# A change to a kernel

A Trainium2 kernel in Tile for eight cores. Each change is traced through the code before it is run; then its result is given, and at the end why.

## The inputs

From the reference program:

~~~python
D_MODEL = 1024
BATCH = 1
SEQ = 512
DEPTH = 1
CHUNK = 64
N_MEM = 256
RWKV_WIDTH = D_MODEL // 2
RWKV_HEAD = 64
RWKV_HEADS = RWKV_WIDTH // RWKV_HEAD
LORA_W = 32
LORA_A = 32
LORA_G = 96
LNX_EPS = 64e-5
SWA_WIDTH = D_MODEL - RWKV_WIDTH
SWA_HEAD = 64
SWA_Q_HEADS = SWA_WIDTH // SWA_HEAD
SWA_KV_HEADS = 2
SWA_REP = SWA_Q_HEADS // SWA_KV_HEADS
WINDOW = 128
WIN_CHUNKS = WINDOW // CHUNK
WIN = WIN_CHUNKS * CHUNK
N_BUCKETS = 32
MAX_DISTANCE = 128
MEM_HEADS = 4
MEM_HEAD = D_MODEL // MEM_HEADS
N_KEYS = 128
N_EXPERTS = N_KEYS * N_KEYS
PEER_HEADS = 8
PEER_TOPK = 16
PEER_DKEY = 256
PEER_HALF = PEER_DKEY // 2
PEER_BLOCK = 128
RMS_EPS = 1e-6
NEG_INF = -1e30
RWKV_SPLITS = (RWKV_WIDTH, RWKV_WIDTH, RWKV_WIDTH, LORA_W, LORA_A, LORA_G)
RWKV_COLS = sum(RWKV_SPLITS)
SWA_Q_COLS = SWA_Q_HEADS * SWA_HEAD
SWA_KV_COLS = SWA_KV_HEADS * SWA_HEAD
SWA_COLS = SWA_Q_COLS + 2 * SWA_KV_COLS
IN_COLS = RWKV_COLS + SWA_COLS
~~~

The reference program's inputs, by name, type and shape, before any split over the cores:

~~~text
x: bfloat16 [1, 512, 1024]
mem: bfloat16 [1, 256, 1024]
g_mix: bfloat16 [1, 1024]
w_in: bfloat16 [1, 1024, 2464]
mu_shift: bfloat16 [1, 1696]
w0: bfloat16 [1, 512]
w_up: bfloat16 [1, 32, 512]
a0: bfloat16 [1, 512]
a_up: bfloat16 [1, 32, 512]
g_up: bfloat16 [1, 96, 512]
k_k: bfloat16 [1, 512]
k_a: bfloat16 [1, 512]
r_k: bfloat16 [1, 8, 64]
lnx_w: bfloat16 [1, 512]
lnx_b: bfloat16 [1, 512]
sinks: bfloat16 [1, 8]
rel_bias: bfloat16 [32, 8]
w_out: bfloat16 [1, 1024, 1024]
g_mem: bfloat16 [1, 1024]
g_memkv: bfloat16 [1, 1024]
w_mq: bfloat16 [1, 1024, 1024]
w_mkv: bfloat16 [1, 1024, 2048]
w_mo: bfloat16 [1, 1024, 1024]
g_ffn: bfloat16 [1, 1024]
w_pq: bfloat16 [1, 1024, 2048]
sub_keys: bfloat16 [1, 8, 2, 128, 128]
expert_u: bfloat16 [1, 16384, 1024]
expert_v: bfloat16 [1, 16384, 1024]
g_final: bfloat16 [1024]
~~~

## The kernel

This version passes the check below. Parts that the changes do not touch are left out, as marked.

~~~python
import math
import ml_dtypes
import numpy as np
import concourse.bass as bass
from concourse import mybir
from concourse.kernels.custom_comms.mesh import (
    tile_mesh_allgather_device,
    tile_mesh_alltoall_device,
    tile_mesh_reducescatter_device,
)
DT = mybir.dt
BF, F, FR, I32 = DT.bfloat16, DT.float32, DT.float32r, DT.int32
OP = mybir.AluOpType
AF = mybir.ActivationFunctionType
AX = mybir.AxisListType
RG = [list(range(8))]
CORES = ("core_a", "core_b", "hbm")
CW = math.exp(-0.5)
BLOCKS = [(0, 1, 16), (1, 1, 8), (2, 2, 5), (4, 4, 3), (8, 8, 1)]
NC_ = sum(na * nb for _, na, nb in BLOCKS)
def input_shard_spec():
    c = CORES
    return {
        "w0": (None, c), "a0": (None, c), "k_k": (None, c), "k_a": (None, c),
        "lnx_w": (None, c), "lnx_b": (None, c), "r_k": (None, c, None),
        "w_up": (None, None, c), "a_up": (None, None, c), "g_up": (None, None, c),
        "sinks": (None, c), "rel_bias": (None, c),
        "expert_u": (None, c, None), "expert_v": (None, c, None),
    }
def _bucket(rel):
    half, max_exact = 16, 8
    n = abs(rel)
    if n < max_exact:
        b = n
    else:
        nf = np.float32(max(n, 1))
        v = np.log(nf / np.float32(max_exact)) / np.float32(math.log(128 / max_exact))
        b = min(max_exact + int(np.float32(v * np.float32(half - max_exact))), half - 1)
    return (half if rel > 0 else 0) + b
def _consts():
    i = np.arange(128)
    p, q = i[:, None], i[None, :]
    cols, off = [], {}
    def add(name, a):
        off[name] = (sum(c.shape[1] for c in cols), a.shape[1])
        cols.append(np.asarray(a, np.float32))
    add("mS", p < q)
    add("mI", p <= q)
    add("l1", (p == q + 1) & (p % 2 == 1))
    add("l1T", (q == p + 1) & (q % 2 == 1))
    for n in (2, 4, 8, 16, 32, 64):
        add(f"lv{n}", (p // n == q // n + 1) & ((p // n) % 2 == 1))
    add("iota", np.broadcast_to(q, (128, 128)))
    add("BD", p // 64 == q // 64)
    add("iota16", np.broadcast_to(np.arange(16)[None], (128, 16)))
    add("scan", np.broadcast_to((np.arange(256) % 128 != 0)[None], (128, 256)))
    add("J", p + q == 127)
# ... lines 58 to 75 left out
    add("pos", np.broadcast_to(pos, (128, NC_)))
    return np.concatenate(cols, 1), off
def kernel(tc, ins, outs, dbg=None):
    nc = tc.nc
    V, S, G, T, SY = nc.vector, nc.scalar, nc.gpsimd, nc.tensor, nc.sync
    def left(name):
        return tc.alloc_tile_pool(name=name, bufs=1, side="left", reuse_waits="tile")
    def right(name):
        return tc.alloc_tile_pool(name=name, bufs=1, side="right", reuse_waits="tile")
    def dump(name, ap):
        if dbg and name in dbg:
            SY.dma_start(out=dbg[name], in_=ap)
    pidS = SY.partition_id()
    PA = left("PA")
    PU = left("PU")
    PW = left("PW")
    R1 = right("R1")
    PP = tc.alloc_tile_pool(name="PP", bufs=1, space=bass.MemoryType.PSUM)
    def ps(shape, dt=F):
        return PP.tile(shape, dt, name="ps", tag="ps", bufs=4)
    def pb(shape, dt=F):
        return PP.tile(shape, dt, name="bg", tag="bg", bufs=2)
    def pc_(shape, dt=F):
        return PP.tile(shape, dt, name="cg", tag="cg", bufs=2)
    def pa(shape, dt, name):
        return PA.tile(shape, dt, name=name)
    def r1(shape, dt, name, tag=None, bufs=1):
        if tag is None:
            return R1.tile(shape, dt, name=name)
        return R1.tile(shape, dt, name=name, tag=tag, bufs=bufs)
    mhalf = pa([128, 8], F, "mhalf")
    G.memset(mhalf[:], -0.5)
    onesF = pa([128, 128], F, "onesF")
    V.memset(onesF[:], 1.0)
    onesR = pa([128, 128], FR, "onesR")
    V.tensor_copy(onesR[:], onesF[:])
    cblob, coff = _consts()
    ncol = cblob.shape[1]
    iddram = nc.inline_tensor(np.eye(128, dtype=ml_dtypes.bfloat16), name="kident")
    cdram = nc.inline_tensor(cblob.astype(ml_dtypes.bfloat16), name="kconst")
    idt = pa([128, 128], BF, "idt")
    SY.dma_start(out=idt[:], in_=iddram[:, :])
    identB = idt[:]
    x = ins["x"][0].rearrange("(n p) d -> n p d", p=128)
    xt = [PW.tile([128, 1024], BF, name=f"xt{n}", tag=f"Q{n}") for n in range(4)]
    for n in range(4):
        SY.dma_start(out=xt[n][:], in_=x[n])
    pstA = r1([32, 128], BF, "pstA")
    pstB = r1([7, 128], BF, "pstB")
    pstM = r1([4, 128], BF, "pstM")
    pstF = r1([8, 128], BF, "pstF")
    def put(eng, dst, row, lo, ap, n):
        f = ap.shape[0]
        src = ap.rearrange("(o f) -> o f", o=1).unsqueeze(1).to_broadcast([1, n, f])
        eng.dma_start(out=dst[row:row + 1, lo:lo + n * f].rearrange("o (h f) -> o h f", h=n), in_=src)
    mu = ins["mu_shift"][0]
    pidG = G.partition_id()
    put(G, pstM, 2, 0, mu[1600:1696], 1)
    put(G, pstM, 2, 96, mu[1536:1568], 1)
    put(G, pstM, 3, 0, mu[1568:1600], 4)
    put(G, pstM, 0, 0, mu[bass.ds(pidG * 64, 64)], 1)
    put(G, pstM, 0, 64, mu[bass.ds(pidG * 64 + 512, 64)], 1)
    put(G, pstM, 1, 0, mu[bass.ds(pidG * 64 + 1024, 64)], 2)
    lup = r1([128, 2, 64], BF, "lup")
    SY.dma_start(out=pstA[0:8, :], in_=ins["g_mix"][0].rearrange("(k p) -> k p", p=128))
    wst = PW.tile([128, 8, 544], BF, name="wst", tag="Qw")
    win = ins["w_in"][0]
    wi = win.rearrange("(k p) n -> p k n", p=128)
    SY.dma_start(out=wst[:, :, 0:160], in_=wi[:, :, 1536:1696])
    for j in (1, 0, 2):
        SY.dma_start(out=wst[:, :, 160 + 64 * j:224 + 64 * j], in_=wi[:, :, bass.ds(pidS * 64 + 512 * j, 64)])
    SY.dma_start(out=wst[:, :, 352:416], in_=wi[:, :, bass.ds(pidS * 64 + 1696, 64)])
    for j in range(2):
        SY.dma_start(out=wst[:, :, 416 + 64 * j:480 + 64 * j], in_=wi[:, :, bass.ds((pidS // 4) * 64 + 2208 + 128 * j, 64)])
    relb = r1([32, 1], BF, "relb")
    SY.dma_start(out=relb[:], in_=ins["rel_bias"][:, :])
    snk = r1([128, 1], BF, "snk")
    SY.dma_start(out=snk[:], in_=ins["sinks"][0:1, 0:1].to_broadcast([128, 1]))
    cst = pa([128, ncol], BF, "cst")
    SY.dma_start(out=cst[:], in_=cdram[:, :])
    for j, nm in enumerate(["g_mem", "g_memkv", "g_ffn"]):
        SY.dma_start(out=pstA[8 * j + 8:8 * j + 16, :], in_=ins[nm][0].rearrange("(k p) -> k p", p=128))
    SY.dma_start(out=pstF[:], in_=ins["g_final"].rearrange("(k p) -> k p", p=128))
    def C(name, lo=0, hi=None):
        o, w = coff[name]
        return cst[:, o + lo:o + (w if hi is None else hi)]
    identF = pa([128, 128], F, "identF")
    sq = r1([128, 1024], BF, "sq")
    ss = pa([128, 8], F, "ss")
    rs = pa([128, 8], F, "rs")
    bst = r1([128, 2, 2, 6], F, "bst")
    bmv = r1([128, 2, 2], F, "bmv")
    dgh = r1([128, 4, 128], BF, "dgh", "t2")
    dgl = r1([128, 4, 128], BF, "dgl", "t3")
    gmix = pa([128, 8], F, "gmix")
    wr = PW.tile([128, 8, 544], FR, name="wr", tag="A2")
    hT = PW.tile([128, 8, 512], FR, name="hT", tag="A1")
    prm = pa([128, 12], F, "prm")
    omu = pa([128, 4], F, "omu")
    hw = pa([128, 2], F, "hw")
    oka = pa([128, 1], F, "oka")
    gns = pa([128, 32], F, "gns")
    lupr = r1([128, 2, 64], FR, "lupr")
    def PR(i):
        return prm[:, i:i + 1]
    def gv(j):
        return gns[:, 8 * j:8 * j + 8]
    def bcast_rows(cols, n, alloc, eng=None):
        pbr = alloc([128, n * 128])
        for j in range(n):
            dg = r1([128, 128], FR, "dg", "dg", 3)
            (eng or V).tensor_scalar(dg[:], identF[:], cols[:, j:j + 1], None, OP.mult)
            T.matmul(pbr[:, j * 128:(j + 1) * 128], onesR[:], dg[:], start=True, stop=True)
        return pbr
    def wscale(eng, dst, src, w):
        g3 = gmix[:].unsqueeze(2).to_broadcast([128, 8, w])
        eng.tensor_tensor(wr[:, :, dst:dst + w], wst[:, :, src:src + w], g3, OP.mult)
    def proj(lo, hi, alloc):
        p = alloc([hi - lo, 512])
        for k in range(8):
            T.matmul(p[:], wr[:, k, lo:hi], hT[:, k, :], start=(k == 0), stop=(k == 7))
        return p
    def keep(p, muc, name, tag):
        a = r1([128, 512], F, name, tag)
        S.activation(a[:], p[:], AF.Copy, scale=omu[:, muc:muc + 1])
        return a
    def shift_stacked(p, a, b, muc, name):
        o = r1([128, 256], F, name)
        pr = slice(b, b + 64)
        G.tensor_copy(o[0:64, 0:1], a[pr, 0:1])
        V.scalar_tensor_tensor(o[0:64, 1:256], p[pr, 0:255], PR(7 + muc)[pr], a[pr, 1:256], OP.mult, OP.add)
        V.scalar_tensor_tensor(o[64:128, :], p[pr, 255:511], PR(7 + muc)[pr], a[pr, 256:512], OP.mult, OP.add)
        return o
    def st(name, dt=F, tag=None):
        return r1([128, 256], dt, name, tag)
    def c2(ap):
        return ap.rearrange("p (c t) -> p c t", c=2)
    ET = mybir.EngineType
    with tc.manual_schedule(engines={ET.PE, ET.Activation, ET.DVE, ET.Pool}):
        V.tensor_copy(identF[:], identB)
        pwm = pb([128, 512])
        for j in range(20):
            T.matmul(pwm[:, 128 * (j % 4):128 * (j % 4) + 128], identB, identB, start=True, stop=True)
        def cols(c):
            G.tensor_tensor(rs[:, c], rs[:, c], mhalf[:, 0:2], OP.pow)
        for n in (0, 2, 3):
            S.activation(sq[:], xt[n][:], AF.Square, accum_out=ss[:, n:n + 1])
        for h in range(2):
            V.bn_stats(bst[:, 0, h, :], xt[1][:, h * 512:h * 512 + 512])
        V.bn_aggr(bmv[:, 0, :], bst[:, 0])
        V.tensor_scalar(bmv[:, 0, 1:2], bmv[:, 0, 1:2], 1e-6, None, OP.add)
        V.scalar_tensor_tensor(rs[:, 1:2], bmv[:, 0, 0:1], bmv[:, 0, 0:1], bmv[:, 0, 1:2], OP.mult, OP.add)
        V.tensor_scalar(rs[:, 0:1], ss[:, 0:1], 1.0 / 1024, 1e-6, OP.mult, OP.add)
        cols(slice(0, 2))
        for n in (2, 3):
            V.tensor_scalar(rs[:, n:n + 1], ss[:, n:n + 1], 1.0 / 1024, 1e-6, OP.mult, OP.add)
        cols(slice(2, 4))
        for row, nm in enumerate(("w0", "a0", "k_k", "k_a")):
            put(G, pstB, row, 0, ins[nm][0], 2)
        put(G, pstB, 4, 0, ins["r_k"][0, 0], 2)
        put(G, pstB, 5, 0, ins["lnx_w"][0], 2)
        put(G, pstB, 6, 0, ins["lnx_b"][0], 2)
        G.dma_start(out=lup[96:128, 0, :], in_=ins["w_up"][0])
        G.dma_start(out=lup[0:32, 0, :], in_=ins["a_up"][0])
        G.dma_start(out=lup[0:96, 1, :], in_=ins["g_up"][0])
        pa_ = pc_([128, 8], BF)
        T.transpose(pa_[:], pstA[0:8, :], identB[0:8, 0:8])
        V.tensor_copy(gmix[:], pa_[:])
        for j in range(56):
            T.matmul(pwm[:, 128 * (j % 4):128 * (j % 4) + 128], identB, identB, start=True, stop=True)
        for n in range(4):
            V.tensor_scalar(dgh[:, n, :], identB, rs[:, n:n + 1], None, OP.mult)
            V.scalar_tensor_tensor(dgl[:, n, :], identF[:], rs[:, n:n + 1], dgh[:, n, :], OP.mult, OP.subtract)
        wscale(G, 512, 32, 32)
        wscale(G, 256, 288, 64)
        for k in range(8):
            pt = ps([128, 512])
            for n in range(4):
                T.matmul(pt[:, n * 128:(n + 1) * 128], xt[n][:, k * 128:(k + 1) * 128], dgh[:, n, :], start=True, stop=False)
                T.matmul(pt[:, n * 128:(n + 1) * 128], xt[n][:, k * 128:(k + 1) * 128], dgl[:, n, :], start=False, stop=True)
            if k in (0, 2, 3, 4, 6):
                S.copy(hT[:, k, :], pt[:])
            else:
                V.tensor_copy(hT[:, k, :], pt[:])
            if k == 0:
                wscale(V, 0, 64, 96)
                wscale(V, 96, 0, 32)
            if k == 2:
                wscale(V, 128, 160, 128)
        G.tensor_copy(lupr[96:128, 0, :], lup[96:128, 0, :])
        G.tensor_copy(lupr[0:32, 0, :], lup[0:32, 0, :])
        G.tensor_copy(lupr[0:96, 1, :], lup[0:96, 1, :])
        wscale(G, 320, 480, 64)
        wscale(G, 384, 352, 128)
        pp_ = pc_([128, 12], BF)
        T.transpose(pp_[:, 8:12], pstM[:], identB[:4, :4])
        V.tensor_copy(prm[:, 7:11], pp_[:, 8:12])
        V.tensor_scalar(omu[:], prm[:, 7:11], -1.0, 1.0, OP.mult, OP.add)
        pp2_ = pc_([128, 8], BF)
        T.transpose(pp2_[:, 0:7], pstB[:], identB[:7, :7])
        V.tensor_copy(prm[:, 0:7], pp2_[:, 0:7])
        V.tensor_scalar(hw[:], prm[:, 0:2], 0.5, None, OP.mult)
        V.tensor_scalar(oka[:], PR(3), -1.0, 1.0, OP.mult, OP.add)
        pg = proj(0, 128, ps)
        gw = r1([128, 512], F, "gw", "t2")
        lor = r1([128, 512], FR, "lor", "t4")
        sg = r1([96, 512], F, "sg", "t5")
        S.activation(gw[:], pg[:], AF.Copy, scale=omu[:, 2:3])
        V.scalar_tensor_tensor(gw[:, 1:512], pg[:, 0:511], PR(9), gw[:, 1:512], OP.mult, OP.add)
        S.activation(lor[96:128, :], gw[96:128, :], AF.Tanh)
        prk = proj(128, 256, ps)
        ark = keep(prk, 0, "ark", "t0")
        S.activation(sg[:], gw[0:96, :], AF.Tanh, scale=0.5)
        k_ = shift_stacked(prk, ark, 64, 0, "k_")
        pad = proj(512, 544, pb)
        BDR = r1([128, 128], FR, "BDR")
        G.tensor_copy(BDR[:], C("BD"))
        pz = ps([64, 512])
        T.matmul(pz[:], lupr[96:128, 0, :], lor[96:128, :], start=True, stop=True)
        adr = r1([32, 512], FR, "adr", "t3")
        kkr, k2 = st("kkr", tag="u2"), st("k2", FR, tag="u3")
        S.activation(k2[:], k_[:], AF.Square, scale=PR(2))
        S.activation(adr[:], pad[:], AF.Copy, scale=omu[0:32, 3:4])
        V.tensor_scalar(kkr[:], k_[:], PR(2), None, OP.mult)
        V.scalar_tensor_tensor(adr[:, 1:512], pad[:, 0:511], PR(10)[0:32], adr[:, 1:512], OP.mult, OP.add)
        sw, av, gT = st("sw"), st("av"), st("gT")
        for th in range(2):
            S.activation(sw[64 * th:64 * th + 64, :], pz[:, 256 * th:256 * th + 256], AF.Tanh, bias=hw[0:64, 0:1], scale=0.5)
        pv = proj(256, 384, ps)
        pk = pc_([128, 2, 2])
        for cc in range(2):
            T.matmul(pk[:, cc, :], k2[:, cc * 128:cc * 128 + 128], BDR[:, 0:128:64], start=True, stop=True)
        rn = r1([128, 4], F, "rn")
        V.tensor_scalar(rn[:].rearrange("p (h c) -> p c h", h=2), pk[:], 1e-24, None, OP.max)
        G.tensor_tensor(rn[:], rn[:], mhalf[:, 0:4], OP.pow)
        paa = ps([64, 512])
        T.matmul(paa[:], lupr[0:32, 0, :], adr[:], start=True, stop=True)
        for th in range(2):
            S.activation(av[64 * th:64 * th + 64, :], paa[:, 256 * th:256 * th + 256], AF.Tanh, bias=hw[0:64, 1:2], scale=0.5)
        V.tensor_scalar(sw[:], sw[:], 0.5, 0.5, OP.mult, OP.add)
        pq = proj(384, 512, pb)
        L, Lm = st("L", tag="u0"), st("Lm", tag="u1")
        V.tensor_tensor_scan(L[:], C("scan"), sw[:], 0.0, OP.mult, OP.add)
        P, Pm, Pi = st("P"), st("Pm"), st("Pi")
        S.activation(P[:], L[:], AF.Exp, scale=-CW)
        S.activation(Pi[:], L[:], AF.Exp, scale=CW)
        V.tensor_tensor(Lm[:], L[:], sw[:], OP.subtract)
        S.activation(Pm[:], Lm[:], AF.Exp, scale=-CW)
        rnb = bcast_rows(rn, 4, pc_, G)
        r_ = shift_stacked(prk, ark, 0, 0, "r_")
        kk = st("kk", tag="u5")
        for th in range(2):
            o = slice(64 * th, 64 * th + 64)
            V.tensor_tensor(kk[o, :], kkr[o, :], rnb[o, 256 * th:256 * th + 256], OP.mult)
        V.tensor_scalar(av[:], av[:], 0.5, 0.5, OP.mult, OP.add)
        AR = r1([128, 2, 2, 128], FR, "AR", "t0")
        BT, KT = r1([128, 2, 128], FR, "BT"), r1([128, 2, 128], FR, "KT")
        ap_ = st("ap_", tag="sw_")
        V.tensor_tensor(ap_[:], av[:], Pi[:], OP.mult)
        V.tensor_tensor(AR[:, :, 1, :], c2(r_[:]), c2(P[:]), OP.mult)
        V.scalar_tensor_tensor(AR[:, :, 0, :], c2(kk[:]), -1.0, c2(Pm[:]), OP.mult, OP.mult)
        V.tensor_tensor(BT[:], c2(kk[:]), c2(ap_[:]), OP.mult)
        V.tensor_scalar(lor[0:96, :], sg[:], 0.5, 0.5, OP.mult, OP.add)
        km, tmp = st("km"), st("tmp", tag="u6")
        S.activation(tmp[:], av[:], AF.Identity, scale=PR(3), bias=oka[:])
        BTf, KTf = BT[:].bitcast(F), KT[:].bitcast(F)
    av_ = keep(pv, 1, "av_", "t1")
    v_ = shift_stacked(pv, av_, 0, 1, "v_")
    vsT = r1([64, 512], BF, "vsT")
    S.copy(vsT[:], pv[64:128, :])
    qT = r1([64, 512], BF, "qT")
    ksT = r1([64, 512], BF, "ksT")
    S.activation(qT[:], pq[0:64, :], AF.Copy, scale=0.125)
    S.copy(ksT[:], pq[64:128, :])
    pgt = pb([64, 512])
    T.matmul(pgt[:], lupr[0:96, 1, :], lor[0:96, :], start=True, stop=True)
    for th in range(2):
        S.copy(gT[64 * th:64 * th + 64, :], pgt[:, 256 * th:256 * th + 256])
    V.tensor_tensor(km[:], k_[:], tmp[:], OP.mult)
    V.tensor_tensor(KT[:], c2(km[:]), c2(Pi[:]), OP.mult)
    pg_ = pc_([128, 32], BF)
    T.transpose(pg_[:], pstA[:], identB[:32, :32])
    V.tensor_copy(gns[:], pg_[:])
    pbv = pb([1, 384])
    T.matmul(pbv[:], relb[:], C("oh")[0:32, :], start=True, stop=True)
    bvec = r1([1, 384], F, "bvec")
    S.copy(bvec[:], pbv[:])
    bdr = nc.dram_tensor("bias_vec", [384], F)
    SY.dma_start(out=bdr[:].rearrange("(o f) -> o f", o=1), in_=bvec[:])
    han = r1([128, 256], F, "han")
    hsrc = bdr[0:383]
    SY.dma_start(out=han[:], in_=bass.AP(tensor=hsrc.tensor, offset=hsrc.offset, ap=[[1, 128], [1, 256]]))
    JF = r1([128, 128], F, "JF")
    G.tensor_copy(JF[:], C("J"))
    pbi = pb([128, 256])
    T.matmul(pbi[:], JF[:], han[:], start=True, stop=True)
    bias = r1([128, 256], F, "bias")
    V.tensor_tensor(bias[:], pbi[:], C("bmask"), OP.add)
    snf = r1([128, 1], F, "snf")
    V.tensor_copy(snf[:], snk[:])
    mld = PW.tile([128, 8, 512], BF, name="mld", tag="kvg")
    memt = mld[:, 0:4, :].rearrange("p a b -> p (a b)").rearrange("p (n d) -> p n d", n=2)
    wkv = mld[:, 4:8, :].rearrange("p a b -> p (a b)").rearrange("p (k n) -> p k n", k=8)
    SY.dma_start(out=memt, in_=ins["mem"][0].rearrange("(n p) d -> p n d", p=128))
    wk = ins["w_mkv"][0].rearrange("(k p) n -> p k n", p=128)
    SY.dma_start(out=wkv[:, :, 0:128], in_=wk[:, :, bass.ds(pidS * 128, 128)])
    SY.dma_start(out=wkv[:, :, 128:256], in_=wk[:, :, bass.ds(pidS * 128 + 1024, 128)])
    xo = pa([64, 1024], BF, "xo")
    SY.dma_start(out=xo[:], in_=ins["x"][0, bass.ds(pidS * 64, 64), :])
    wq0 = PW.tile([128, 4, 1024], BF, name="wq0", tag="Qw")
    wqs = ins["w_mq"][0].rearrange("(k p) n -> p k n", p=128)
    SY.dma_start(out=wq0[:], in_=wqs[:, 0:4, :])
    wq = [wq0[:, k, :] for k in range(4)]
    for k in range(4, 8):
        wqk = PW.tile([128, 1024], BF, name=f"wq{k}", tag=f"Q{k - 4}")
        SY.dma_start(out=wqk[:], in_=wqs[:, k, :])
        wq.append(wqk[:])
    uT = PU.tile([128, 8, 2048], BF, name="uT")
    eu = ins["expert_u"][0].rearrange("(i e) d -> i e d", e=128)
    AabT = r1([128, 4, 128], BF, "AabT")
    X0 = r1([128, 4, 128], BF, "X0")
    XT0 = r1([128, 4, 128], BF, "XT0")
    ArbT, AakT, ArkT = (r1([128, 4, 128], FR, n, t) for n, t in (("ArbT", "t1"), ("AakT", "t2"), ("ArkT", "t3")))
    def bc(m, n):
        return m.unsqueeze(1).to_broadcast([128, n, 128])
    p3s = []
    for th in range(2):
# ... lines 403 to 412 left out
        V.tensor_tensor(ArbT[:, cs, :], p2[:, :, 1, :], bc(C("mI"), 2), OP.mult)
    XTf = r1([128, 4, 128], FR, "XTf", "t4")
    Xc = [X0[:, 0:2, :], X0[:, 2:4, :]]
    XTc = [XT0[:, 0:2, :], XT0[:, 2:4, :]]
    for n in (2, 4, 8, 16, 32, 64):
        last, first = n == 64, n == 2
        for th in range(2):
            py = ps([128, 2, 128])
            for j in range(2):
                T.matmul(py[:, j, :], AabT[:, 2 * th + j, :], Xc[th][:, j, :], start=True, stop=not first)
                if first:
                    T.matmul(py[:, j, :], AabT[:, 2 * th + j, :], identB, start=False, stop=True)
            pxx = ps([128, 2, 2, 128])
            if not last:
                T.matmul(pxx[:, 0], identB, Xc[th], start=True, stop=False)
                if first:
                    T.matmul(pxx[:, 0], identB, bc(identB, 2), start=False, stop=False)
            Y = r1([128, 2, 128], BF, "Y", f"Ys{th}", 2)
            V.tensor_tensor(Y[:], py[:], bc(C(f"lv{n}"), 2), OP.mult)
            if not last:
                if first:
                    T.matmul(pxx[:, 0], identB, Y[:], start=False, stop=False)
                for j in range(2):
                    T.matmul(pxx[:, 0, j, :], XTc[th][:, j, :], Y[:, j, :], start=False, stop=(j == 1))
                Xn = r1([128, 2, 128], BF, "Xn", f"Xs{th}", 2)
                S.copy(Xn[:], pxx[:, 0])
                Xc[th] = Xn[:]
            for j in range(2):
                T.matmul(pxx[:, 1, j, :], Y[:, j, :], XTc[th][:, j, :], start=True, stop=not first)
                if first:
                    T.matmul(pxx[:, 1, j, :], Y[:, j, :], identB, start=False, stop=False)
                    T.matmul(pxx[:, 1, j, :], identB, identB, start=False, stop=True)
            if last:
                XTn = XTf[:, 2 * th:2 * th + 2, :]
            else:
                XTn = r1([128, 2, 128], BF, "XTn", f"XTs{th}", 2)[:]
            V.tensor_tensor(XTn, pxx[:, 1], XTc[th], OP.add)
            XTc[th] = XTn
    pgf = pc_([128, 128])
    T.matmul(pgf[:], C("sel8")[0:8, :], pstF[:], start=True, stop=True)
    gfin = pa([128, 128], BF, "gfin")
    S.copy(gfin[:], pgf[:])
    iotaX = pa([128, 128, 16], BF, "iotaX")
    G.tensor_copy(iotaX[:], C("iota").unsqueeze(2).to_broadcast([128, 128, 16]))
    i16X = pa([128, 16, 64], BF, "i16X")
    G.tensor_copy(i16X[:], C("iota16").unsqueeze(2).to_broadcast([128, 16, 64]))
    for th in range(2):
        o = slice(64 * th, 64 * th + 64)
        cs = slice(2 * th, 2 * th + 2)
        p3 = pb([128, 2, 2, 128])
        for cc in range(2):
            T.matmul(p3[:, cc], KT[o, cc, :], AR[o, cc], start=True, stop=True)
        V.tensor_tensor(AakT[:, cs, :], p3[:, :, 0, :], bc(C("mS"), 2), OP.mult)
        V.tensor_tensor(ArkT[:, cs, :], p3[:, :, 1, :], bc(C("mI"), 2), OP.mult)
    bh, kh = st("bh", tag="u0"), st("kh", tag="u1")
    for cc in range(2):
        s = slice(cc * 128, cc * 128 + 128)
        e = cc * 128 + 127
        S.activation(bh[:, s], BTf[:, cc, :], AF.Copy, scale=P[:, e:e + 1])
        S.activation(kh[:, s], KTf[:, cc, :], AF.Copy, scale=P[:, e:e + 1])
    def to_tok(src, dst):
        p = pb([128, 2, 128])
        for cc in range(2):
            T.transpose(p[:, cc, :], src(cc), identF[:])
        if dst is not None:
            S.copy(dst[:], p[:])
        return p
    vT = r1([128, 2, 128], FR, "vT", "u3")
    to_tok(lambda cc: v_[:, cc * 128:cc * 128 + 128], vT)
    W = r1([128, 4, 128], FR, "W", "t5")
    pat = to_tok(lambda cc: AR[:, cc, 0, :].bitcast(F), None)
    S.copy(W[:, :, 0:64].rearrange("p (h c) f -> p c h f", h=2), pat[:].rearrange("p c (h f) -> p c h f", h=2))
    bhT = r1([128, 2, 128], FR, "bhT", "u5")
    to_tok(lambda cc: bh[:, cc * 128:cc * 128 + 128], bhT)
    khT = r1([128, 2, 128], FR, "khT")
    to_tok(lambda cc: kh[:, cc * 128:cc * 128 + 128], khT)
    pav = pb([128, 4, 64])
# ... lines 490 to 498 left out
    for th in range(2):
        S.copy(rt0[:, 2 * th:2 * th + 2, :], AR[64 * th:64 * th + 64, :, 1, :].bitcast(F))
    rk = r1([128, 256], FR, "rk", "as_")
    V.scalar_tensor_tensor(rk[:], r_[:], PR(4), km[:], OP.mult, OP.mult)
    pbn = pb([128, 256])
    T.matmul(pbn[:], BDR[:], rk[:], start=True, stop=True)
    bv = st("bv", tag="u4")
    V.tensor_tensor(bv[:], pbn[:], v_[:], OP.mult)
    V.tensor_scalar(bv[:], bv[:], PR(6), None, OP.add)
    M = r1([128, 4, 128], FR, "M", "rsbM")
    Q = r1([64, 4, 64], FR, "Q")
    GT = r1([64, 4, 128], FR, "GT")
# ... lines 511 to 517 left out
    for c in range(3):
        th, cc = c // 2, c % 2
        f = slice(th * 64, th * 64 + 64)
        if c > 0:
            pqm = ps([64, 64])
            T.matmul(pqm[:], M[:, c, 0:64], bhT[:, cc, f], start=True, stop=True)
            V.scalar_tensor_tensor(Q[:, c, :], identF[0:64, 0:64], Pend[:, c:c + 1], pqm[:], OP.mult, OP.add)
        pz_ = ps([64, 64])
        T.matmul(pz_[:], bhT[:, cc, f], M[:, c, 64:128], start=True, stop=False)
        T.matmul(pz_[:], khT[:, cc, f], vT[:, cc, f], start=False, stop=(c == 0))
        if c > 0:
            T.matmul(pz_[:], Q[:, c, :], Zs[c][:], start=False, stop=True)
        z = r1([64, 64], FR, f"Z{c}")
        V.tensor_copy(z[:], pz_[:])
        Zs.append(z)
# ... lines 533 to 539 left out
    for c in range(4):
        th, cc = c // 2, c % 2
        f = slice(th * 64, th * 64 + 64)
        T.matmul(po[:, c, :], ArbT[:, c, :], M[:, c, 64:128], start=True, stop=False)
        T.matmul(po[:, c, :], ArkT[:, c, :], vT[:, cc, f], start=False, stop=(c == 0))
        if c > 0:
            T.matmul(po[:, c, :], GT[:, c, :], Zs[c][:], start=False, stop=True)
        V.bn_stats(bs[:, c, :], po[:, c, :])
        V.bn_aggr(mv[:, c, :], bs[:, c, :])
    on = r1([128, 2, 2, 64], F, "on", "u2")
# ... lines 550 to 554 left out
    def b4(ap):
        return ap.rearrange("p (h c) -> p h c", h=2).unsqueeze(3).to_broadcast([128, 2, 2, 64])
    V.tensor_tensor(on3, po4, b4(mv[:, :, 0]), OP.subtract)
    V.tensor_tensor(on3, on3, b4(rv[:]), OP.mult)
    pot = ps([128, 2, 128])
    for cc in range(2):
        T.transpose(pot[:, cc, :], on[:, cc, :, :].rearrange("p h f -> p (h f)"), identF[:])
    ya = st("ya", tag="u6")
    V.scalar_tensor_tensor(ya[:], pot[:].rearrange("p c t -> p (c t)"), PR(5), bv[:], OP.mult, OP.add)
    V.tensor_tensor(ya[:], ya[:], gT[:], OP.mult)
    ysend = pa([128, 8, 2, 64], BF, "ysend")
    yrecv = pa([128, 8, 2, 64], BF, "yrecv")
    yh = st("yh", BF)
    S.copy(yh[:], ya[:])
    for th in range(2):
        o = slice(64 * th, 64 * th + 64)
        def s4(ap):
            return ap[o, :].rearrange("p (s t) -> p s t", s=4)
# ... lines 573 to 575 left out
    for n in range(4):
        T.transpose(pvs[:, n, :], vsT[:, n * 128:(n + 1) * 128], identB[0:64, 0:64])
    vs = r1([128, 4, 64], BF, "vs")
    S.copy(vs[:], pvs[:])
    lg = r1([128, 4, 256], F, "lg")
    G.memset(lg[:, 0, 0:128], -1e30)
    for pr in range(2):
        pl = pb([128, 2, 256])
        for j in range(2):
            n = 2 * pr + j
            lo = 128 if n == 0 else 0
            T.matmul(pl[:, j, lo:256], qT[:, n * 128:(n + 1) * 128], ksT[:, n * 128 - 128 + lo:n * 128 + 128], start=True, stop=True)
            V.tensor_tensor(lg[:, n, lo:], pl[:, j, lo:], bias[:, lo:], OP.add)
# ... lines 589 to 598 left out
    for n in range(4):
        S.activation(pbb[:, n, :], lg[:, n, :], AF.Copy, scale=mx[:, 4, n:n + 1])
    pT = r1([128, 4, 2, 128], BF, "pT")
    for pr in range(2):
        ppt = pb([128, 2, 2, 128], BF)
        for j in range(2):
            for h in range(2):
                T.transpose(ppt[:, j, h, :], pbb[:, 2 * pr + j, h * 128:(h + 1) * 128], identB)
        S.copy(pT[:, 2 * pr:2 * pr + 2], ppt[:])
    pot2 = pb([128, 4, 128])
    for n in range(4):
        h0 = 1 if n == 0 else 0
        for h in range(h0, 2):
            T.matmul(pot2[64:128, n, :], vs[:, n - 1 + h, :], pT[:, n, h, :], start=(h == h0), stop=(h == 1))
# ... lines 613 to 621 left out
    def flip(un, dst):
        pt = pc_([128, 8, 128], BF)
        for k in range(8):
            T.transpose(pt[:, k, :], un[:, k * 128:(k + 1) * 128], identB)
        for h in range(2):
            S.copy(dst[:, 4 * h:4 * h + 4, :], pt[:, 4 * h:4 * h + 4, :])
    def expand_u(lo, hi):
        for i in range(lo, hi):
            un = PU.tile([128, 1024], BF, name="un", tag="un", bufs=3)
            SY.dma_start(out=un[:], in_=eu[i])
            flip(un, uT[:, :, i * 128:(i + 1) * 128])
# ... lines 633 to 637 left out
    mrb = r1([128, 256], F, "mrb")
    S.copy(mrb[:], bcast_rows(rs[:, 4:6], 2, pc_)[:])
    mw = PW.tile([128, 2, 8, 256], FR, name="mw", tag="A2")
    mT, wkvr = mw[:, 0], mw[:, 1]
    for k in range(0, 8, 2):
        pt = pc_([128, 2, 256], BF)
        for kk2 in range(2):
            for n in range(2):
                T.transpose(pt[:, kk2, n * 128:(n + 1) * 128], memt[:, n, (k + kk2) * 128:(k + kk2 + 1) * 128], identB)
        for kk2 in range(2):
            S.activation(mT[:, k + kk2, :], pt[:, kk2, :], AF.Copy, scale=gv(2)[:, k + kk2:k + kk2 + 1])
    G.tensor_copy(wkvr, wkv)
    pkT = pc_([128, 256])
    for k in range(8):
        T.matmul(pkT[:], wkvr[:, k, 0:128], mT[:, k, :], start=(k == 0), stop=(k == 7))
    pvm = pc_([128, 2, 128])
    for n in range(2):
        for k in range(8):
            T.matmul(pvm[:, n, :], mT[:, k, n * 128:(n + 1) * 128], wkvr[:, k, 128:256], start=(k == 0), stop=(k == 7))
    kvs = pa([128, 768], BF, "kvs")
    kvg = PW.tile([128, 8, 768], BF, name="kvg", tag="kvg")
    kf = r1([128, 256], F, "kf")
# ... lines 660 to 664 left out
    tile_mesh_allgather_device(tc, kvg[:], kvs[:], "R p f -> S p R f", replica_groups=RG)
    xoT = pa([128, 8, 64], F, "xoT")
    pxo = pc_([128, 8, 64], BF)
    for k in range(8):
        T.transpose(pxo[:, k, :], xo[:, k * 128:(k + 1) * 128], identB[0:64, 0:64])
    S.copy(xoT[:], pxo[:])
    expand_u(7, 16)
    skT = PU.tile([128, 16, 128], BF, name="skT")
    sks = ins["sub_keys"][0].rearrange("h p k d -> k (h p) d")
    for j in range(2):
        un = PU.tile([128, 1024], BF, name="un", tag="un", bufs=3)
        SY.dma_start(out=un[:].rearrange("k (a d) -> k a d", a=8), in_=sks[:, 8 * j:8 * j + 8, :])
        flip(un, skT[:, 8 * j:8 * j + 8, :])
    wo = PW.tile([128, 8, 1024], BF, name="wo", tag="A1")
    SY.dma_start(out=wo[0:64], in_=ins["w_out"][0, 0:512].rearrange("(c p) n -> p c n", p=64))
    SY.dma_start(out=wo[64:128], in_=ins["w_out"][0, 512:1024].rearrange("(c p) n -> p c n", p=64))
    R1.release()
    R3 = right("R3")
    wm = R3.tile([128, 8, 1024], BF, name="wm", tag="wm")
    G.tensor_copy(wm[0:1, 0, 0:1], yrecv[0:1, 0, 0, 0:1])
    SY.dma_start(out=wm[:], in_=ins["w_mo"][0].rearrange("(k p) n -> p k n", p=128))
    wpsrc = ins["w_pq"][0].rearrange("(k p) n -> p k n", p=128)
    wp = []
    for j in range(2):
        w = R3.tile([128, 8, 1024], BF, name=f"wp{j}", tag=f"W{j}")
        G.tensor_copy(w[0:1, 0, 0:1], yrecv[0:1, 0, 0, 0:1])
        SY.dma_start(out=w[:], in_=wpsrc[:, :, j * 1024:(j + 1) * 1024])
        wp.append(w)
    def p2(shape, dt, name, tag=None, bufs=1):
        if tag is None:
            return R3.tile(shape, dt, name=name)
        return R3.tile(shape, dt, name=name, tag=tag, bufs=bufs)
    def norm_rstd(xT, n, alloc):
        sqr = p2([128, 8, 64], FR, "sqr", "sqr")
        S.activation(sqr[:, :, 0:n], xT, AF.Square)
        p = alloc([n, 2])
        for k in range(8):
            T.matmul(p[:], sqr[:, k, 0:n], onesR[:, 0:2], start=(k == 0), stop=(k == 7))
# ... lines 703 to 705 left out
        dgn = p2([64, 64], F, "dgn", "dgn")
        G.tensor_scalar(dgn[0:n, 0:n], identF[0:n, 0:n], rt1[0:n], None, OP.mult)
        pr = alloc([128, n])
        T.matmul(pr[:], onesF[0:n, :], dgn[0:n, 0:n], start=True, stop=True)
        ri = p2([128, 64], F, "ri", "ri")
        V.tensor_copy(ri[:, 0:n], pr[:])
        return ri[:, 0:n].unsqueeze(1).to_broadcast([128, 8, n])
    def hilo(src, tag):
        hl = p2([128, 2, 8, 64], BF, "hl" + tag, tag)
        S.copy(hl[:, 0], src)
        V.tensor_tensor(hl[:, 1], src, hl[:, 0], OP.subtract)
        return hl
    def gain(xT, gj):
        xg = p2([128, 8, 64], F, "xg", "xg")
        V.tensor_tensor(xg[:], xT[:], gv(gj).unsqueeze(2).to_broadcast([128, 8, 64]), OP.mult)
        return xg
    pw = ps([128, 8, 64])
    for m in range(8):
        for c in range(8):
            for h in range(2):
                T.matmul(pw[:, m, :], wo[:, c, m * 128:(m + 1) * 128], yrecv[:, c, h, :], start=(c == 0 and h == 0), stop=(c == 7 and h == 1))
    x1 = pa([128, 8, 64], F, "x1")
    V.tensor_tensor(x1[:], pw[:], xoT[:], OP.add)
    dump("x1", x1[:].rearrange("p k t -> p (k t)"))
    h2l = hilo(gain(x1, 1)[:], "hlA")
    pqq = ps([128, 8, 64])
    for m in range(8):
        for k in range(8):
            for h in range(2):
                T.matmul(pqq[:, m, :], wq[k][:, m * 128:(m + 1) * 128], h2l[:, h, k, :], start=(k == 0 and h == 0), stop=(k == 7 and h == 1))
    ri2 = norm_rstd(x1[:], 64, pb)
    qs = p2([128, 8, 64], F, "qs", "qs", 2)
# ... lines 738 to 740 left out
    for hd in range(4):
        hp = hd % 2
        first = True
        for half in range(2):
            c = 2 * hd + half
            for a, b in ((0, 0), (0, 1), (1, 0)):
                T.matmul(plg[64 * hp:64 * hp + 64, hd // 2, :], ql[:, a, c, :], kvg[:, c, 256 * b:256 * b + 256],
                         start=first, stop=(half == 1 and a == 1))
                first = False
    mm = p2([128, 8], F, "mm")
    V.tensor_reduce(mm[:, 0:2], plg[:], AX.X, OP.max)
    V.tensor_scalar(mm[:, 2:4], mm[:, 0:2], -1.0 / 16, None, OP.mult)
    pex = p2([128, 2, 256], F, "pex", "sI")
    for j in range(2):
        S.activation(pex[:, j, :], plg[:, j, :], AF.Exp, bias=mm[:, 2 + j:3 + j], scale=1.0 / 16, accum_out=mm[:, 4 + j:5 + j])
    V.reciprocal(mm[:, 6:8], mm[:, 4:6])
    pbf = p2([128, 2, 256], BF, "pbf", "eq")
# ... lines 758 to 760 left out
    for j in range(2):
        for n in range(2):
            T.transpose(ptp[:, j, n, :], pbf[:, j, n * 128:(n + 1) * 128], identB)
    PT = p2([128, 2, 2, 128], BF, "PT", "xg")
    V.tensor_copy(PT[:], ptp[:])
# ... lines 766 to 774 left out
    for m in range(8):
        for k in range(8):
            T.matmul(pmo[:, m, :], wm[:, k, m * 128:(m + 1) * 128], oT[:, k, :], start=(k == 0), stop=(k == 7))
    x2 = pa([128, 8, 64], F, "x2")
    V.tensor_tensor(x2[:], pmo[:], x1[:], OP.add)
    dump("x2", x2[:].rearrange("p k t -> p (k t)"))
    PW.release()
    PG = left("PG")
# ... lines 783 to 785 left out
    ri3 = norm_rstd(x2[:], 64, pb)
    tsend = pa([128, 512], BF, "tsend")
    V.tensor_tensor(tsend[:].rearrange("p (k t) -> p k t", k=8), xg3[:], ri3, OP.mult)
    tg = PG.tile([128, 8, 512], BF, name="tg")
# ... lines 790 to 802 left out
    iotaI = p2([128, 128], I32, "iotaI")
    G.tensor_copy(iotaI[:], C("iota"))
    posI = p2([128, NC_], I32, "posI")
    G.tensor_copy(posI[:], C("pos"))
# ... lines 807 to 873 left out
    NPC, TP = 4, 16
    ohb = p2([128, 2, 2, 128, TP], BF, "ohb", "wm")
    gr = PG.tile([128, NPC, 8, 16, TP], BF, name="gr")
    for pc in range(NPC):
        oh = ohb[:, pc % 2]
        def tb(q):
            return rtT[:, q, pc * TP:(pc + 1) * TP].unsqueeze(1).to_broadcast([128, 128, TP])
# ... lines 881 to 883 left out
        gsd = PG.tile([128, 8, 16, TP], BF, name="gsd", tag="gsd", bufs=2)
# ... lines 885 to 893 left out
    for j in range(2):
        w = R3.tile([128, 8, 1024], BF, name=f"ev{j}", tag=f"W{j}")
        G.tensor_copy(w[0:1, 0, 0:1], tg[0:1, 0, 0:1])
        SY.dma_start(out=w[:], in_=evs[:, 8 * j:8 * j + 8, :])
        ev.append(w)
    gl = PG.tile([128, NPC, 16, 8, TP], BF, name="gl")
# ... lines 900 to 911 left out
    def gate(pc):
        V.tensor_tensor(gl[:, pc], gl[:, pc], gr[:, pc].rearrange("p s i t -> p i s t"), OP.mult)
    def vgroup(pc, d):
        hf, m = d // 4, d % 4
        if d == 0:
            ods[pc] = PG.tile([128, 8, TP, 8], BF, name="od", tag="od", bufs=2)
# ... lines 918 to 925 left out
        if d == 7:
            rsds[pc] = PG.tile([128, 8, 8 * TP], BF, name="rsd", tag="rsd", bufs=2)
            tile_mesh_alltoall_device(tc, rsds[pc][:], ods[pc][:].rearrange("p s t m -> p s (t m)"), replica_groups=RG)
    def total(pc):
        pT = pTs[pc] = pb([128, 128])
        T.matmul(pT[:], x2t[:, pc * TP:(pc + 1) * TP, :].rearrange("p t m -> p (t m)"), identF[:], start=True, stop=False)
        for s in range(8):
            T.matmul(pT[:], rsds[pc][:, s, :], identB, start=False, stop=(s == 7))
        sqo = PG.tile([128, 128], F, name="sqo")
        ssf = PG.tile([128, 1], F, name="ssf", tag="ssf", bufs=2)
        S.activation(sqo[:], pT[:], AF.Square, accum_out=ssf[:])
        pTs[pc] = (pT, ssf)
    def finish(pc):
        pT, ssf = pTs[pc]
        pss = pc_([128, 1])
        T.matmul(pss[:], B8F[:], ssf[:], start=True, stop=True)
        rtf = PG.tile([128, 1], F, name="rtf", tag="rtf", bufs=2)
        V.tensor_scalar(rtf[:], pss[:], 1.0 / 1024, 1e-6, OP.mult, OP.add)
        G.tensor_tensor(rtf[:], rtf[:], mhalf[:, 0:1], OP.pow)
        fo = PG.tile([128, 128], BF, name="fo", tag="fo", bufs=2)
        V.scalar_tensor_tensor(fo[:], pT[:], rtf[:], gfin[:], OP.mult, OP.mult)
        fg = PG.tile([128, 8, 128], BF, name="fg", tag="fg", bufs=2)
        tile_mesh_allgather_device(tc, fg[:], fo[:], "R p f -> S p R f", replica_groups=RG)
        SY.dma_start(out=out3[pc], in_=fg[:])
# ... lines 950 to 968 left out
~~~

## The check

Each version is built for the chip and then run in the instruction-level simulator with its race detector on. The run must end, and the outputs must be finite and agree with the reference within bounds. A version can fail by a data race, a semaphore race, a deadlock, NaN or inf, wrong values, a read of memory that it has not written, or a refusal by the build. The simulator fills memory that was never written with NaN and refuses most reads of bytes that still belong to an earlier tile. Tile gives a tile its slot at its first write; tiles of one tag take their slots in the order in which the code first writes them, while other ready work may be reordered; a deadlock over slots is found when the kernel is built.

## Change 1, to the kernel above

~~~diff
--- before.py
+++ after.py
@@ -147,6 +147,9 @@
     SY.dma_start(out=wst[:, :, 352:416], in_=wi[:, :, bass.ds(pidS * 64 + 1696, 64)])
     for j in range(2):
         SY.dma_start(out=wst[:, :, 416 + 64 * j:480 + 64 * j], in_=wi[:, :, bass.ds((pidS // 4) * 64 + 2208 + 128 * j, 64)])
+    SY.dma_start(out=lup[96:128, 0, :], in_=ins["w_up"][0])
+    SY.dma_start(out=lup[0:32, 0, :], in_=ins["a_up"][0])
+    SY.dma_start(out=lup[0:96, 1, :], in_=ins["g_up"][0])
     relb = r1([32, 1], BF, "relb")
     SY.dma_start(out=relb[:], in_=ins["rel_bias"][:, :])
     snk = r1([128, 1], BF, "snk")
@@ -180,11 +183,14 @@
         return prm[:, i:i + 1]
     def gv(j):
         return gns[:, 8 * j:8 * j + 8]
-    def bcast_rows(cols, n, alloc, eng=None):
+    def bcast_rows(cols, n, alloc, eng=False):
         pbr = alloc([128, n * 128])
         for j in range(n):
             dg = r1([128, 128], FR, "dg", "dg", 3)
-            (eng or V).tensor_scalar(dg[:], identF[:], cols[:, j:j + 1], None, OP.mult)
+            if eng and j % 2:
+                S.activation(dg[:], identF[:], AF.Copy, scale=cols[:, j:j + 1])
+            else:
+                V.tensor_scalar(dg[:], identF[:], cols[:, j:j + 1], None, OP.mult)
             T.matmul(pbr[:, j * 128:(j + 1) * 128], onesR[:], dg[:], start=True, stop=True)
         return pbr
     def wscale(eng, dst, src, w):
@@ -202,7 +208,7 @@
     def shift_stacked(p, a, b, muc, name):
         o = r1([128, 256], F, name)
         pr = slice(b, b + 64)
-        G.tensor_copy(o[0:64, 0:1], a[pr, 0:1])
+        V.tensor_copy(o[0:64, 0:1], a[pr, 0:1])
         V.scalar_tensor_tensor(o[0:64, 1:256], p[pr, 0:255], PR(7 + muc)[pr], a[pr, 1:256], OP.mult, OP.add)
         V.scalar_tensor_tensor(o[64:128, :], p[pr, 255:511], PR(7 + muc)[pr], a[pr, 256:512], OP.mult, OP.add)
         return o
@@ -232,22 +238,19 @@
         cols(slice(2, 4))
         for row, nm in enumerate(("w0", "a0", "k_k", "k_a")):
             put(G, pstB, row, 0, ins[nm][0], 2)
+        wscale(G, 512, 32, 32)
+        wscale(G, 256, 288, 64)
         put(G, pstB, 4, 0, ins["r_k"][0, 0], 2)
         put(G, pstB, 5, 0, ins["lnx_w"][0], 2)
         put(G, pstB, 6, 0, ins["lnx_b"][0], 2)
-        G.dma_start(out=lup[96:128, 0, :], in_=ins["w_up"][0])
-        G.dma_start(out=lup[0:32, 0, :], in_=ins["a_up"][0])
-        G.dma_start(out=lup[0:96, 1, :], in_=ins["g_up"][0])
         pa_ = pc_([128, 8], BF)
         T.transpose(pa_[:], pstA[0:8, :], identB[0:8, 0:8])
         V.tensor_copy(gmix[:], pa_[:])
-        for j in range(56):
+        for j in range(36):
             T.matmul(pwm[:, 128 * (j % 4):128 * (j % 4) + 128], identB, identB, start=True, stop=True)
         for n in range(4):
             V.tensor_scalar(dgh[:, n, :], identB, rs[:, n:n + 1], None, OP.mult)
             V.scalar_tensor_tensor(dgl[:, n, :], identF[:], rs[:, n:n + 1], dgh[:, n, :], OP.mult, OP.subtract)
-        wscale(G, 512, 32, 32)
-        wscale(G, 256, 288, 64)
         for k in range(8):
             pt = ps([128, 512])
             for n in range(4):
@@ -262,11 +265,13 @@
                 wscale(V, 96, 0, 32)
             if k == 2:
                 wscale(V, 128, 160, 128)
+        wscale(G, 320, 480, 64)
+        wscale(G, 384, 352, 128)
         G.tensor_copy(lupr[96:128, 0, :], lup[96:128, 0, :])
         G.tensor_copy(lupr[0:32, 0, :], lup[0:32, 0, :])
         G.tensor_copy(lupr[0:96, 1, :], lup[0:96, 1, :])
-        wscale(G, 320, 480, 64)
-        wscale(G, 384, 352, 128)
+        BDR = r1([128, 128], FR, "BDR")
+        G.tensor_copy(BDR[:], C("BD"))
         pp_ = pc_([128, 12], BF)
         T.transpose(pp_[:, 8:12], pstM[:], identB[:4, :4])
         V.tensor_copy(prm[:, 7:11], pp_[:, 8:12])
@@ -288,8 +293,6 @@
         S.activation(sg[:], gw[0:96, :], AF.Tanh, scale=0.5)
         k_ = shift_stacked(prk, ark, 64, 0, "k_")
         pad = proj(512, 544, pb)
-        BDR = r1([128, 128], FR, "BDR")
-        G.tensor_copy(BDR[:], C("BD"))
         pz = ps([64, 512])
         T.matmul(pz[:], lupr[96:128, 0, :], lor[96:128, :], start=True, stop=True)
         adr = r1([32, 512], FR, "adr", "t3")
@@ -321,7 +324,7 @@
         S.activation(Pi[:], L[:], AF.Exp, scale=CW)
         V.tensor_tensor(Lm[:], L[:], sw[:], OP.subtract)
         S.activation(Pm[:], Lm[:], AF.Exp, scale=-CW)
-        rnb = bcast_rows(rn, 4, pc_, G)
+        rnb = bcast_rows(rn, 4, pc_, True)
         r_ = shift_stacked(prk, ark, 0, 0, "r_")
         kk = st("kk", tag="u5")
         for th in range(2):
@@ -338,6 +341,12 @@
         V.tensor_scalar(lor[0:96, :], sg[:], 0.5, 0.5, OP.mult, OP.add)
         km, tmp = st("km"), st("tmp", tag="u6")
         S.activation(tmp[:], av[:], AF.Identity, scale=PR(3), bias=oka[:])
+        iotaX = pa([128, 128, 16], BF, "iotaX")
+        G.tensor_copy(iotaX[:], C("iota").unsqueeze(2).to_broadcast([128, 128, 16]))
+        i16X = pa([128, 16, 64], BF, "i16X")
+        G.tensor_copy(i16X[:], C("iota16").unsqueeze(2).to_broadcast([128, 16, 64]))
+        JF = r1([128, 128], F, "JF")
+        G.tensor_copy(JF[:], C("J"))
         BTf, KTf = BT[:].bitcast(F), KT[:].bitcast(F)
     av_ = keep(pv, 1, "av_", "t1")
     v_ = shift_stacked(pv, av_, 0, 1, "v_")
@@ -365,8 +374,6 @@
     han = r1([128, 256], F, "han")
     hsrc = bdr[0:383]
     SY.dma_start(out=han[:], in_=bass.AP(tensor=hsrc.tensor, offset=hsrc.offset, ap=[[1, 128], [1, 256]]))
-    JF = r1([128, 128], F, "JF")
-    G.tensor_copy(JF[:], C("J"))
     pbi = pb([128, 256])
     T.matmul(pbi[:], JF[:], han[:], start=True, stop=True)
     bias = r1([128, 256], F, "bias")
@@ -452,10 +459,6 @@
     T.matmul(pgf[:], C("sel8")[0:8, :], pstF[:], start=True, stop=True)
     gfin = pa([128, 128], BF, "gfin")
     S.copy(gfin[:], pgf[:])
-    iotaX = pa([128, 128, 16], BF, "iotaX")
-    G.tensor_copy(iotaX[:], C("iota").unsqueeze(2).to_broadcast([128, 128, 16]))
-    i16X = pa([128, 16, 64], BF, "i16X")
-    G.tensor_copy(i16X[:], C("iota16").unsqueeze(2).to_broadcast([128, 16, 64]))
     for th in range(2):
         o = slice(64 * th, 64 * th + 64)
         cs = slice(2 * th, 2 * th + 2)
~~~

### Trace

1. The diff, hunk by hunk.
 - Three DMAs into `lup` (`[96:128, 0]`, `[0:32, 0]`, `[0:96, 1]`) move from G's queue to `SY`, before `relb`.
 - `bcast_rows` takes a flag: odd `j` writes `dg` (tag `dg`, 3 slots) on S, even `j` on V; formerly all on V or on the given engine.
 - `shift_stacked` copies column 0 on V instead of G.
 - `wscale(G, 512, 32, 32)` and `wscale(G, 256, 288, 64)` move up, between the `put`s of `pstB`, touching `wr`, `wst`, `gmix`.
 - The warm-up run into `pwm` shrinks from 56 to 36 matmuls.
 - Two more G `wscale`s go ahead of the `lupr` copies; `BDR` and its G copy move up.
 - `rnb` passes `True`.
 - `iotaX`, `i16X` and `JF` with their G copies move to the end of the manual block, and are removed from their old places.

2. `lup` on SY. Are the three regions disjoint, and is the tile there? `lup = r1([128, 2, 64], BF, "lup")` stands before `SY.dma_start(out=pstA[0:8, :]...`. Regions are rows 96 to 127 of slab 0, rows 0 to 31 of slab 0, rows 0 to 95 of slab 1: no overlap. The readers are `G.tensor_copy(lupr[96:128, 0, :], lup[96:128, 0, :])` and its two siblings, with exactly the same slices, later in the code. The transfers are BF to BF, as the tile states and as the other loads of inputs on SY do, so no cast is asked of that queue if the inputs are BF. The Trainium skill's page on DMA says cast and accumulate need GpSimd, while plain copies suit SP. The reads depend on the SY writes, and Tile supplies the semaphores. This closes.

3. `bcast_rows` with `True`, four trips. j=0: V writes slot 0 with `identF` times `rn[:, 0:1]`. j=1: S writes slot 1, `AF.Copy` with a `[128, 1]` scale, FR output, SBUF to SBUF. j=2: V writes slot 2. j=3: S needs slot 0 again. Could that stall for ever? Slot 0 frees when the matmul of j=0 has read it; that matmul needs V's j=0 write and `onesR`, both earlier. T reaches it after `pq`, whose operands come earlier still. S at this point has finished `Pm`, which needs `Lm` from V, issued before V's j=0. No cycle. `rn` itself comes from `G.tensor_tensor(rn[:], ...pow)`, before the call. The other caller, `bcast_rows(rs[:, 4:6], 2, pc_)`, has `eng=False` and stays on V, as before. Closes.

4. `shift_stacked` on V. `V.tensor_copy(o[0:64, 0:1], a[pr, 0:1])` with `pr` = 64..127 for `k_`: one SBUF input, start partition 64, output at 0. The hang described by the Trainium skill's VectorE page needs an instruction with two SBUF tensor inputs in different quadrants; this copy has one. As second party B it would need an exposed A with two such inputs. The neighbouring `scalar_tensor_tensor` has `p` in PSUM and `a` in SBUF, so it is not an A. `a` is written by S in `keep` before. Closes.

5. The moved `wscale` calls. What do they read, and who wrote it by then? The body is `g3 = gmix[:].unsqueeze(2).to_broadcast([128, 8, w])` followed by `eng.tensor_tensor(wr[:, :, dst:dst + w], wst[:, :, src:src + w], g3, OP.mult)`. `wst` columns 32..63 and 288..351 come from SY loads (0:160, and 160+64·2 = 288 to 352), before the block. `gmix` is the other operand.
 The writers of `gmix`: `gmix = pa([128, 8], F, "gmix")` gives only the name. The one writing line printed is `V.tensor_copy(gmix[:], pa_[:])`.
 Order of the code after the change: four `put`s of rows 0 to 3; `wscale(G, 512, 32, 32)`; `wscale(G, 256, 288, 64)`; three `put`s; `pa_ = pc_([128, 8], BF)`; `T.transpose(pa_[:], pstA[0:8, :], ...)`; `V.tensor_copy(gmix[:], pa_[:])`.
 So both G reads of `gmix` stand before its first and only write. Before the change they stood after the `dgh`/`dgl` loop, past that write.

6. Can anything order them the other way? Tile derives dependencies from the access history at trace time: when the G instruction is recorded, `gmix` has no writer, so no wait on V can be attached. The later V write sees an earlier reader, so the edge made is write-after-read: V waits for G, the reverse of what is needed. The block is a `manual_schedule` naming Pool and DVE, and the write cannot be pulled ahead of a read it must follow. The tile also receives its slot at its first write, which has not happened when G reads. Hence G multiplies by bytes that no instruction of this kernel has written under that name.
 The first read is of 128 partitions by 8 floats, for `wr[:, :, 512:544]`; the second for `wr[:, :, 256:320]`. Were execution to go on, NaN would fill those columns, and `pad = proj(512, 544, pb)` and `pv` would carry it. The unwritten read comes first.

7. The remaining places. The other `wscale(G, 320, 480, 64)` and `wscale(G, 384, 352, 128)` stay after the `gmix` write. The 36 matmuls only warm the array; `pwm` is read by no printed line. `BDR` is copied from `cst` loaded by SY before the block, and first read at `pk`; fine. `iotaX`, `i16X`, `JF` read `cst` too; their tiles have their own names without a rotating tag, and their readers come later. `JF` is read at `pbi` after the block. The bytes are the same as before, only claimed earlier.

8. Weighing. All moves but one close. The fault at `wscale(G, 512, 32, 32)` holds on every schedule, since the sole write of `gmix` follows it in the code and can only be ordered behind it. It should be met as a read of never-written memory, whether noticed when the tile without a slot is read or in the simulator; NaN downstream, or a stop in the build over the missing slot, is the less likely label.

Verdict before the run: it reads memory that it has not written, or goes out of bounds (chance of passing: 3 in 100).

### Result

The version read memory that it had not written, or went out of bounds.

~~~text
concourse.bass_interp.WorkerFailure: Worker process crashed during simulation: 1 (exit code 1), 2 (exit code 1), 3 (exit code 1), 4 (exit code 1), 5 (exit code 1), 6 (exit code 1), 7 (exit code 1), 8 (exit code 1)
Worker 1 raised RuntimeError: Attempt to read data for sbuf tensor gmix_170 (id: 31) accessed memory that's uninitialized
(The other workers' errors are in this exception's `raised`, and on stderr.)
~~~

## Trying a fix

Step 5 already found this fault: `gmix_170` is the tile `gmix`, read by `wscale(G, 512, 32, 32)` ahead of its only write. The repair moves that write up, with its transpose, and so keeps both calls ahead of the last three `put`s.

~~~diff
--- before.py
+++ after.py
@@ -239,4 +239,7 @@
         for row, nm in enumerate(("w0", "a0", "k_k", "k_a")):
             put(G, pstB, row, 0, ins[nm][0], 2)
+        pa_ = pc_([128, 8], BF)
+        T.transpose(pa_[:], pstA[0:8, :], identB[0:8, 0:8])
+        V.tensor_copy(gmix[:], pa_[:])
         wscale(G, 512, 32, 32)
         wscale(G, 256, 288, 64)
@@ -244,7 +247,4 @@
         put(G, pstB, 5, 0, ins["lnx_w"][0], 2)
         put(G, pstB, 6, 0, ins["lnx_b"][0], 2)
-        pa_ = pc_([128, 8], BF)
-        T.transpose(pa_[:], pstA[0:8, :], identB[0:8, 0:8])
-        V.tensor_copy(gmix[:], pa_[:])
         for j in range(36):
             T.matmul(pwm[:, 128 * (j % 4):128 * (j % 4) + 128], identB, identB, start=True, stop=True)
~~~

Each read of `gmix` now follows its write, so G waits for V. The three moved lines pass only G instructions, so the orders of T and V stay as they were. The transpose needs `pstA[0:8, :]` and `identB`, both loaded before, so no cycle arises. No tile or slot is added. What remains is a fault that the first one hid, in the S writes of `dg` or the earlier `iotaX` copies; none is visible. Chance of passing: 90 in 100.

The patched version passed the check.

The run confirms that `gmix` is written before it is read; the patched version was not run on a chip. The patch cures the fault and keeps the change whole. Pool's last three `put`s now queue behind scalings that wait for the transpose and V's copy. Moving the two calls below `V.tensor_copy(gmix[:], pa_[:])` instead would also mend the order, but would give up their place ahead of those `put`s.

## Why change 1 failed

Tile builds read-after-write waits from the accesses already traced. A read that stands in the code before the only write of its tile gets no wait on it, and the write can only be ordered behind the read. In the kernel before the change both calls stood after the copy into `gmix`, which protected them.

A chip would be harmed too (not run): the code's order lets Pool scale those `wr` columns by leftover bytes.

The trace in hindsight. Steps 5 and 6 decided it: the two moved reads precede the only write of `gmix`, and the tracker cannot place a later write ahead of them.

Step 6 holds in its details too: columns 512 to 543 feed `proj(512, 544, pb)`, which is `pad`, and columns 256 to 319 feed `proj(256, 384, ps)`, which is `pv`. The failing run stopped at the unwritten read, in the simulation, so step 8's alternatives, NaN downstream or a stop in the build, did not occur.

The other moves in the change stand unaltered in the patched version, which passed.

To carry over. When an instruction is moved earlier in a Tile kernel, list every operand that it reads, including those a helper such as `wscale` takes from the enclosing scope, and check that the write whose bytes it needs still comes first in the code.
